# A change to a kernel

A Trainium2 kernel in raw Bass. Each change is traced through the code before it is run; then its result is given, and at the end why.

## The inputs

From the reference program:

~~~python
D_MODEL = 1024
BATCH = 1
SEQ = 512
DEPTH = 1
PLE_DIM = 256
HEAD_DIM = 64
MOBA_HEADS = 8
MOBA_BLOCK = 256
MOBA_TOPK = 3
MOBA_Q_CHUNK = 32
NSA_HEADS = 8
NSA_KV_GROUPS = 2
NSA_HPG = NSA_HEADS // NSA_KV_GROUPS
NSA_CMP_LEN = 32
NSA_CMP_STRIDE = 16
NSA_CMP_HIDDEN = 2 * HEAD_DIM
NSA_SEL_BLOCK = 64
NSA_SEL_TOPN = 16
NSA_WINDOW = 512
NSA_Q_CHUNK = 64
WIN_Q_BLOCK = 128
REL_BUCKETS = 32
REL_MAX_DIST = 128
N_ATTN_HEADS = MOBA_HEADS + NSA_HEADS
MOBA_WIDTH = MOBA_HEADS * HEAD_DIM
NSA_WIDTH = NSA_HEADS * HEAD_DIM
NSA_KV_WIDTH = NSA_KV_GROUPS * HEAD_DIM
NSA_GATE_COLS = 3 * NSA_HEADS
MERGE_COLS = 2 * D_MODEL
IN_SIZES = (MOBA_WIDTH, MOBA_WIDTH, MOBA_WIDTH, NSA_WIDTH) + (NSA_KV_WIDTH,) * 6 + (NSA_GATE_COLS, MERGE_COLS)
IN_COLS = 3 * MOBA_WIDTH + NSA_WIDTH + 6 * NSA_KV_WIDTH + NSA_GATE_COLS + MERGE_COLS
D_FF = 128 * (-(-8 * D_MODEL // (3 * 128)))
CONV_W = 3
RMS_EPS = 1e-6
SCALE = HEAD_DIM ** -0.5
kernel_name = 'hybrid_moba_nsa_convffn_ple'
~~~

The reference program's inputs, by name, type and shape:

~~~text
x: float32 [1, 512, 1024]
p: float32 [1, 1, 512, 256]
rel_bias: float32 [16, 32]
attn_norm: float32 [1, 1024]
w_in: float32 [1, 1024, 4888]
moba_q_gain: float32 [1, 64]
moba_k_gain: float32 [1, 64]
nsa_q_gain: float32 [1, 64]
nsa_k_gain: float32 [1, 3, 64]
cmp_pos_k: float32 [1, 32, 64]
cmp_w1_k: float32 [1, 2048, 128]
cmp_w2_k: float32 [1, 128, 64]
cmp_pos_v: float32 [1, 32, 64]
cmp_w1_v: float32 [1, 2048, 128]
cmp_w2_v: float32 [1, 128, 64]
w_br_moba: float32 [1, 512, 1024]
w_br_nsa: float32 [1, 512, 1024]
w_o: float32 [1, 1024, 1024]
ffn_norm: float32 [1, 1024]
w_up: float32 [1, 1024, 5632]
conv_w: float32 [1, 3, 5632]
conv_b: float32 [1, 5632]
w_down: float32 [1, 2816, 1024]
w_ple_gate: float32 [1, 1024, 1024]
w_ple: float32 [1, 256, 1024]
~~~

## The kernel

This version passes the check below. Parts that the changes do not touch are left out, as marked.

~~~python
import itertools
from contextlib import ExitStack
import numpy as np
import concourse.bass as bass
from concourse import mybir
ALU = mybir.AluOpType
ACT = mybir.ActivationFunctionType
F32 = mybir.dt.float32
F32R = mybir.dt.float32r
I32 = mybir.dt.int32
AX = mybir.AxisListType.X
P = 128
S, D, DH = 512, 1024, 64
NT, KT = S // P, D // P
# ... lines 15 to 20 left out
CW = 384
C_MQ, C_MK, C_NQ, C_KC, C_KS, C_NG, C_MG = 0, 512, 1536, 2048, 2304, 2816, 2840
NPAIR = 8
NGATE = 2 * D // P
EPS = 1e-6
BIG = 1e30
PITCH = 640
NREP = 16
# ... lines 29 to 52 left out
def layer(nc, A, out):
# ... lines 54 to 60 left out
    def ucols(w):
        return {0: 2 * P + 24, 6: 2 * P}.get(w, CW)
# ... lines 63 to 83 left out
    gate_end = {j: t for t, (j, kts) in GATE.items() if kts[-1] == KT - 1}
# ... lines 85 to 104 left out
        for half in range(2):
# ... lines 106 to 146 left out
    RING = 8
    TAIL = [(k, slice(0, S)) for k in range(7)] + [(7, slice(0, 256)), (7, slice(256, 512))]
    x_d = A["x"].rearrange("b (t p) d -> (b t) p d", p=P)
# ... lines 150 to 158 left out
    pl_d = A["w_ple"].rearrange("l (k p) n -> (l k) p n", p=P)
    w1_d = [A["cmp_w1_k"].rearrange("l (c p) h -> p (l c) h", p=P), A["cmp_w1_v"].rearrange("l (c p) h -> p (l c) h", p=P)]
    skew_d = nc.dram_tensor("skew", [16, NREP, PITCH], F32, kind="Internal").ap()
    gate_d = nc.dram_tensor("gates", [NGATE, P, S], F32, kind="Internal").ap()
    y_d = nc.dram_tensor("ys", [NPAIR, P, S], F32, kind="Internal").ap()
    pp_d = nc.dram_tensor("pps", [2 * NT, P, S], F32, kind="Internal").ap()
    with ExitStack() as ctx:
        def sem(n):
            return ctx.enter_context(nc.semaphore(n))
# ... lines 168 to 174 stand in the diff
        def r3(o, a, b, arena=R):
# ... lines 176 to 178 left out
        hTh, hTl = r3(0, KT, S), r3(4096, KT, S)
        Wh, Wl = r3(8192, KT, CW), r3(8192 + KT * CW, KT, CW)
        Gh = [r3(14336, KT, P), r3(7296, KT, P, AR)]
        Gl = [r3(15360, KT, P), r3(8320, KT, P, AR)]
# ... lines 183 to 188 stand in the diff
        KCh, KCl = r3(7168, 2, 32, AR), r3(7232, 2, 32, AR)
# ... lines 190 to 195 left out
        raw = f3(0, KT, CW)
# ... lines 197 to 199 left out
        xnat = f3(4096, NT, D)
        tcmp = f3(6144, 4, S)
        qkv = f3(8192, NT, CW)
# ... lines 203 to 206 left out
        gstage = F[:, 12288:12800]
# ... lines 208 to 211 left out
        rows = f3(9216, 3, P)
# ... lines 213 to 230 left out
        ident = F[:, 12800:12928]
        cst = F[:, 12928:13168]
        gsig = F[:, 13168:13264].rearrange("p (t c) -> p t c", t=NT)
        st = F[:, 13264:13392]
        rq = F[:, 13392:13408]
        ones = F[:, 13408:13536]
# ... lines 237 to 241 left out
        neg8 = st[:, 100:102]
# ... lines 243 to 248 stand in the diff
        x_in = [sem(f"x_in{i}") for i in range(NT)]
        const_in, rbt_in, w2c_in = sem("const_in"), sem("rbt_in"), sem("w2c_in")
        raw0_in = [sem("raw0_in0"), sem("raw0_in1")]
# ... lines 252 to 256 left out
        y_out, g_out = sem("y_out"), sem("g_out")
        y_in = sem("y_in")
# ... lines 259 to 265 stand in the diff
        hT_hi, hT_lo = sem("hT_hi"), sem("hT_lo")
        cst_done = sem("cst_done")
# ... lines 268 to 270 left out
        w_used, gate_filled = sem("w_used"), sem("gate_filled")
        dup_pool, dup_act = sem("dup_pool"), sem("dup_act")
        qkv_done = sem("qkv_done")
        sq_done, ss_done = sem("sq_done"), sem("ss_done")
        guess_done, root_done = sem("guess_done"), sem("root_done")
# ... lines 276 to 282 stand in the diff
        strip_c_clear, strip_c_done, ones_again = sem("strip_c_clear"), sem("strip_c_done"), sem("ones_again")
# ... lines 284 to 305 left out
        tok_sum, rdiag_done, bc_mm, bc_done = sem("tok_sum"), sem("rdiag_done"), sem("bc_mm"), sem("bc_done")
# ... lines 307 to 314 left out
        def wait_weights(eng, w, kt):
            if w == 0:
                eng.wait_ge(w0_lo, kt + 1)
            else:
                eng.wait_ge(w_lo[kt % 2], KT // 2 * (w - 1) + kt // 2 + 1)
# ... lines 320 to 326 stand in the diff
                    eng.wait_ge(w_used, (KT - 1) * (w - 1) + kt + 1)
                else:
                    eng.wait_ge(proj_filled, 4 * w)
        def proj_bank(w, tt):
            if w == 0:
                return (0, 1, 4, 5)[tt]
            if w in (3, 4, 5):
                return 7 * (tt % 2)
            return 6 if w <= 2 and tt % 2 and (w, tt) != (2, 3) else 0
# ... lines 336 to 343 left out
        def vec_bank(w, x):
# ... lines 345 to 352 stand in the diff
            return (n - 4) // 2, (0 if br == "slc" else 1)
# ... lines 354 to 379 left out
            return {"cmp": 0, "slc": 1, "win": 2}[br]
# ... lines 381 to 388 stand in the diff
                        wait_weights(sp, w - 1, kt)
                    if w <= 4:
                        n = w - 1
                        src = win[kt][:, 0:1536].rearrange("p (a c) -> p a c", a=3)[:, :, n * P:(n + 1) * P]
                        sp.dma_start(raw[:, kt, :].rearrange("p (a c) -> p a c", a=3), src).then_inc(raw_in[kt], 16)
                    else:
                        n = w - 5
                        if w == 6:
                            src = win[kt][:, C_NQ:C_NQ + 512].rearrange("p (a b c) -> p a b c", a=2, b=2)[:, :, 1, :]
                            sp.dma_start(raw[:, kt, 0:2 * P].rearrange("p (a c) -> p a c", a=2), src).then_inc(raw_in[kt], 16)
                        else:
                            sp.dma_start(raw[:, kt, 0:P], win[kt][:, C_NQ + n * P:C_NQ + (n + 1) * P]).then_inc(raw_in[kt], 16)
                            g = n // 2
                            src = win[kt][:, C_KS:C_KS + 512].rearrange("p (b v c) -> p v b c", b=2, v=2)
                            dst = raw[:, kt, P:P + 256].rearrange("p (v b c) -> p v b c", v=2, b=2)
                            for v in range(2):
                                sp.dma_start(dst[:, v], src[:, v, :, g * DH:(g + 1) * DH]).then_inc(raw_in[kt], 16)
            def load_strips(n):
                if n >= 2:
                    sp.wait_ge(biased, last_t[n - 2] + 1)
                for e in range(2):
                    h = 2 * n + e
                    src = bass.AP(tensor=skew_d.tensor, offset=h * NREP * PITCH + P - 1, ap=[[PITCH - P // NREP, NREP], [-1, P // NREP], [1, S]])
                    sp.dma_start(strip[:, n % 2, e, :], src).then_inc(strip_in[n % 2], 16)
            def load_gate_weights(j):
# ... lines 414 to 416 left out
                sp.dma_start(graw[:, :, :], A["w_in"].rearrange("l (k p) n -> p (l k) n", p=P)[
                    :, :, C_MG + j * P:C_MG + (j + 1) * P]).then_inc(graw_in, 16)
            def spill_gate(j):
                sp.wait_ge(gate_tanh, j + 1)
                sp.dma_start(gate_d[j], gstage).then_inc(g_out, 16)
# ... lines 422 to 436 stand in the diff
                    sp.wait_ge(w2_lo, c - RING + 1)
                dst = raw2[:, c % RING, :]
                n0, n1 = a * 512, (a + 1) * 512
                src = {"bra": lambda: brm[kt][:, n0:n1], "brb": lambda: brn[kt][:, n0:n1], "wo": lambda: wo_d[kt][:, n0:n1],
                       "ple": lambda: pl_d[kt][:, n0:n1], "dn": lambda: dn_d[kt][:, n0:n1], "pg": lambda: pg_d[kt][:, n0:n1],
                       "up": lambda: up_d[kt][:, :, a * 256:(a + 1) * 256]}[kind]()
# ... lines 443 to 459 stand in the diff
                width = part.shape[1]
                sp.dma_start(skew_d[:, :, c0:c0 + width], part.unsqueeze(1).broadcast_to([16, NREP, width])).then_inc(skew_out, 16)
            spill_gate(0)
            load_unit(2, range(KT))
# ... lines 464 to 550 left out
            for i, (k, cs) in enumerate(TAIL):
                sp.wait_ge(o_done, i + 1)
                ng, tt = k // 4, k % 4
                part = slice(ng * 512 + cs.start, ng * 512 + cs.stop)
# ... lines 555 to 559 left out
        def _(pool):
# ... lines 561 to 586 left out
            def split_chunk(c):
                pool.wait_ge(w2_hi, c + 1)
                pool.tensor_tensor(W2l[:, c % RING, :], raw2[:, c % RING, :], W2h[:, c % RING, :].bitcast(F32),
                                   ALU.subtract).then_inc(w2_lo, 1)
            def scale(t):
# ... lines 592 to 597 left out
                if s["br"] == "own":
                    pool.tensor_scalar(p_, p_, r, 1.0, ALU.mult, ALU.mult).then_inc(scaled, 1)
                else:
                    h = cat(s["br"]) * HN + 2 * (s["n"] - 4) + s["e"]
                    pool.tensor_scalar(p_, p_, r, gsig[:, s["i"], h:h + 1], ALU.mult, ALU.mult).then_inc(scaled, 1)
            def root(w, half, rounds):
# ... lines 604 to 607 left out
                for i in rounds:
                    done = 12 * number + 4 * i
                    pool.tensor_tensor(a, y, y, ALU.mult).then_inc(root_done, 1)
                    pool.wait_ge(root_done, done + 1)
                    pool.tensor_tensor(a, a, v, ALU.mult).then_inc(root_done, 1)
                    pool.wait_ge(root_done, done + 2)
                    pool.tensor_scalar(a, a, -0.5, 1.5, ALU.mult, ALU.add).then_inc(root_done, 1)
                    pool.wait_ge(root_done, done + 3)
# ... lines 616 to 622 stand in the diff
            split_gate(0)
            pool.wait_ge(rbt_in, 16)
            pool.wait_ge(pool_const, 9)
            for b, (lo, hi) in enumerate(bucket_edges()):
                ins = pool.tensor_scalar(rtab[:, S - hi:S - lo], rbt[:, b:b + 1].broadcast_to([16, hi - lo]), -1.0, None, ALU.mult)
            ins.then_inc(rtab_done, 1)
            pool.wait_ge(cst_done, 1)
            for tt in range(2):
                pool.wait_ge(qkv_done, tt + 1)
# ... lines 632 to 671 left out
            pool.memset(ones, 1.0).then_inc(ones_again, 1)
            for c in range(NC):
                if c >= 4:
                    if c == 4:
                        pool.wait_ge(gate_filled, NGATE)
                    if c < RING:
                        pool.wait_ge(yt_hi, 2 * (c - 4) + 1)
                        pool.tensor_tensor(yTl[:, 2 * (c - 4), :], ytmp[:, 2 * (c - 4), :], yTh[:, 2 * (c - 4), :].bitcast(F32),
                                           ALU.subtract).then_inc(yt_lo[0], 1)
# ... lines 681 to 683 left out
                for mg in range(1):
                    for m in range(4):
                        if mg == 0 and c == cidx[("wo", mg, KT - 1)] + 7:
# ... lines 687 to 690 left out
                            else:
                                pool.wait_ge(ssq_done, kt)
# ... lines 693 to 708 stand in the diff
                    act.wait_ge(gsig_tanh, 1)
                if w > 1:
# ... lines 711 to 717 stand in the diff
                    nc.scalar.activation(Wh[:, kt, 0:ucols(w)], raw[:, kt, 0:ucols(w)], ACT.Copy).then_inc(w_hi, 1)
            def squares_tile(w, tt):
                q = (w - 2) * NT + tt
                act.wait_ge(qkv_done, 4 * w + tt + 1)
# ... lines 722 to 725 left out
                nc.scalar.activation(sqt2[:, q % 2, 0:nvec(w) * DH], qkv[:, tt, 0:nvec(w) * DH], ACT.Square).then_inc(sq_done, 1)
            def squares(w):
                k = nvec(w)
                act.wait_ge(qkv_done, 4 * w + 4)
                act.wait_ge(cmp_hidden, 1)
                nc.scalar.activation(sq[:, :, 0:k * DH], qkv[:, :, 0:k * DH], ACT.Square).then_inc(sq_done, 1)
            def vec_high(x):
                act.wait_ge(vec_filled, vec_number(1, x))
                c = column(1, x)
                dst, g = (QQ[0][:, c, :], GQ) if c < 2 else (Kh[:, 0, c - 2, :], GQ + 1)
                nc.scalar.activation(dst, PS[:, vec_bank(1, x), :], ACT.Copy, scale=cst[:, g:g + 1]).then_inc(vec_hi, 1)
            def tile_high(w, tt):
# ... lines 738 to 741 left out
                for v0, v1, kind, sl, g in vec_groups(w):
                    dst = QQ[sl][:, :, q] if kind == "q" else Kh[:, sl, v0 - 2:v1 - 2, q]
                    ins = nc.scalar.activation(dst, PS[:, 1, P * v0:P * v1].rearrange("p (v c) -> p v c", v=v1 - v0), ACT.Copy, scale=cst[:, g:g + 1])
                ins.then_inc(vec_hi, 1)
            def exp(t):
                s = STEPS[t]
                act.wait_ge(biased, t + 1)
                if s["br"] == "cmp":
                    pc = prob[:, t % 4, :].rearrange("p (q c) -> p q c", q=NT)[:, :, 0:2 * 32]
                    nc.scalar.activation(pc, pc, ACT.Exp, scale=-1.0).then_inc(exped, 1)
                else:
                    nk = P * (s["i"] + 1)
                    nc.scalar.activation(prob[:, t % 4, 0:nk], prob[:, t % 4, 0:nk], ACT.Exp, bias=mneg[:, t % 4:t % 4 + 1],
                                         scale=-1.0, accum_out=rsum[:, t % 4:t % 4 + 1]).then_inc(exped, 1)
# ... lines 756 to 766 left out
            def take_probs(t):
# ... lines 768 to 772 left out
                if s["br"] == "cmp":
                    nc.scalar.activation(PT[:, u % 4, 0, :], PS[:, 4 + t % 2, :], ACT.Copy).then_inc(pt_done, 1)
                else:
# ... lines 776 to 785 stand in the diff
                nc.scalar.activation(Gh[j % 2], graw, ACT.Copy).then_inc(g_hi, 1)
            def split_chunk(c):
# ... lines 788 to 790 left out
                if c == 0:
# ... lines 792 to 815 stand in the diff
            take_gate(0)
# ... lines 817 to 831 left out
            act.wait_ge(pool_const, 9)
# ... lines 833 to 978 left out
        def _(dve):
# ... lines 980 to 996 left out
            def rsqrt(y, src, inv_n, wdt, parts=P):
                v, a = st[0:parts, 40:40 + wdt], st[0:parts, 60:60 + wdt]
                first_guess(y, v, a, src, inv_n)
                for _ in range(3):
                    newton(y, v, a)
            def w_high(w, kts):
                for kt in kts:
                    wait_unit(dve, w, kt)
                    nc.vector.tensor_copy(Wh[:, kt, 0:ucols(w)], raw[:, kt, 0:ucols(w)]).then_inc(w_hi, 1)
            def w_low(w, kts):
                c = ucols(w)
                for kt in kts:
                    if kt % 2 == 0:
                        dve.wait_ge(w_hi, KT * w + kt + 1)
                        nc.vector.tensor_tensor(Wl[:, kt, 0:c], raw[:, kt, 0:c], Wh[:, kt, 0:c].bitcast(F32), ALU.subtract).then_inc(w_lo[0], 1)
            def split_unit(w, kts):
                for k0 in kts[::2]:
                    w_high(w, range(k0, k0 + 2))
                    w_low(w, range(k0, k0 + 2))
            def gate_high(j):
                dve.wait_ge(graw_in, 16 * (j + 1))
                if j > 1:
                    dve.wait_ge(gate_filled, j - 1)
                nc.vector.tensor_copy(Gh[j % 2], graw).then_inc(g_hi, 1)
# ... lines 1021 to 1045 stand in the diff
                nc.vector.tensor_copy(tcmp[DH:P, x, 0:S - 1], PS[DH:P, vec_bank(0, x), 1:S]).then_inc(tcmp_b, 1)
# ... lines 1047 to 1052 stand in the diff
                k, q = nvec(w), (w - 2) * NT + tt
                dve.wait_ge(sq_done, q + 2)
                nc.vector.reduce_sum(ss[:, k * tt:k * (tt + 1)], sqt2[:, q % 2, 0:k * DH].rearrange("p (v c) -> p v c", v=k), AX).then_inc(ss_done, 1)
            def norm_first():
# ... lines 1057 to 1062 stand in the diff
                for half in range(2):
                    v = slice(half, 4, 2)
                    for a in range(2):
                        ins = nc.vector.tensor_tensor(qn[:, :, v, a * DH:(a + 1) * DH], i[:, :, v, :],
                                                      r[:, :, v].unsqueeze(3).broadcast_to([P, NT, 2, DH]), ALU.mult)
                    ins.then_inc(norm_done, 1)
            def guess(w, half):
                c = slice(8 * half, 8 * half + 8)
                dve.wait_ge(ss_done, NT * (w - 2) + 2 * half + 2)
                if w > 2:
                    dve.wait_ge(norm_done, norm_number(w - 1, 2 * half + 1))
                first_guess(rq[:, c], st[:, 40:56][:, c], st[:, 60:76][:, c], ss[:, c], 1.0 / DH, guess_done)
            def normalise(w, tt):
# ... lines 1076 to 1081 left out
                nc.vector.tensor_tensor(o, i, r, ALU.mult).then_inc(norm_done, 1)
# ... lines 1083 to 1091 left out
            def tile_low(w, tt):
                q = slice(P * tt, P * (tt + 1))
                dve.wait_ge(vec_hi, vec_number(w, tt) - 4)
                for v0, v1, kind, sl, g in vec_groups(w):
                    r0 = DH if kind == "q" else 0
                    hi = QQ[sl][r0:P, :, q] if kind == "q" else Kh[:, sl, v0 - 2:v1 - 2, q]
                    dst = hi if kind == "q" else Kl[:, sl, v0 - 2:v1 - 2, q]
# ... lines 1099 to 1101 left out
            def bias(t):
# ... lines 1103 to 1109 left out
                if s["br"] != "cmp":
                    nk = P * (i + 1)
                    nc.vector.tensor_tensor_reduce(out=prob[:, t % 4, 0:nk], in0=PS[:, 2 + t % 2, 0:nk], in1=strip[:, n % 2, e, S - nk:S],
                                                   scale=1.0, scalar=3e38, op0=ALU.add, op1=ALU.min,
                                                   accum_out=mneg[:, t % 4:t % 4 + 1]).then_inc(biased, 1)
# ... lines 1115 to 1160 left out
            for g in range(2):
                ins = nc.vector.scalar_tensor_tensor(out=KCl[:, g, 0:NCMP], in0=PS[:, cmp_bank["turned"], 32 * g:32 * g + NCMP], scalar=cst[:, GQ + 3:GQ + 4],
                                                     in1=KCh[:, g, 0:NCMP].bitcast(F32), op0=ALU.mult, op1=ALU.subtract)
# ... lines 1164 to 1168 left out
            for t in range(T + LAG):
                n, k, w = (STEPS[t]["n"], STEPS[t]["k"], STEPS[t]["n"] + 2) if t < T else (NPAIR, 0, 0)
                if t < T:
# ... lines 1172 to 1177 stand in the diff
                    tile_low(*TURN[t - 1])
# ... lines 1179 to 1184 left out
                for j, end in gate_end.items():
# ... lines 1186 to 1189 left out
                if T - 2 <= t < T + 1:
                    m = 2 * (t - T + 2) + 1
                    dve.wait_ge(yt_hi, m + 1)
                    nc.vector.tensor_tensor(yTl[:, m, :], ytmp[:, m, :], yTh[:, m, :].bitcast(F32), ALU.subtract).then_inc(yt_lo[1], 1)
# ... lines 1194 to 1201 left out
            nc.vector.tensor_tensor(yTl[:, 7, :], PS[:, 6, :], yTh[:, 7, :].bitcast(F32), ALU.subtract).then_inc(y_evac, 1)
# ... lines 1203 to 1273 left out
            for mg in range(2):
                for m in range(4):
                    i = 4 * mg + m
                    dve.wait_ge(chunk_done, cidx[("dn", mg, NF - 1)] + 1)
                    nc.vector.tensor_tensor(x1T[:, i, :], PS[:, 4 * mg + m, :], x1T[:, i, :], ALU.add).then_inc(x2_done, 1)
                for kt in range(4 * mg, 4 * mg + 4):
                    dve.wait_ge(x2_hi, kt + 1)
                    nc.vector.tensor_tensor(h2l[:, kt, :], x1T[:, kt, :], h2h[:, kt, :].bitcast(F32), ALU.subtract).then_inc(x2_lo, 1)
# ... lines 1282 to 1284 left out
            for i, (k, cs) in enumerate(TAIL):
# ... lines 1286 to 1288 left out
                nc.vector.scalar_tensor_tensor(out=thb[:, k % 4, cs], in0=thb[:, k % 4, cs], scalar=1.0, in1=ppb[:, k % 4, cs],
                                               op0=ALU.add, op1=ALU.mult).then_inc(th_mul, 1)
# ... lines 1291 to 1293 left out
                nc.vector.tensor_tensor(o, o, thb[:, k % 4, cs], ALU.add).then_inc(o_done, 1)
        @block.tensor
        def _(pe):
# ... lines 1297 to 1300 left out
            def turn_consts():
                pe.wait_ge(const_in, 16 * 11)
# ... lines 1303 to 1317 stand in the diff
                    before = 4 * w + tt - (1 if w > 5 or (w, tt) in ((2, 3), (3, 0)) else 2)
# ... lines 1319 to 1328 stand in the diff
                        ins.then_inc(w_used, 1)
# ... lines 1330 to 1346 left out
            def turn_tile(w, tt):
                pe.wait_ge(vec_lo, vec_number(w, tt) - 5)
                pe.wait_ge(norm_done, norm_number(w, tt))
                for v in range(4):
                    ins = nc.tensor.transpose(PS[:, 1, P * v:P * (v + 1)], qn[:, tt, v, :], ident)
                ins.then_inc(vec_filled, 1)
            def gate(j, kts=range(KT)):
# ... lines 1354 to 1360 stand in the diff
                        pe.wait_ge(qkv_done, 4 * j + 4)
                for kt in kts:
                    if kt == 4:
                        pe.wait_ge(g_lo[1], j + 1)
                    ins = three(PS[:, 7, :], Gh[j % 2][:, kt, :], Gl[j % 2][:, kt, :], hTh[:, kt, :], hTl[:, kt, :], kt == 0, kt == KT - 1)
                if kts[-1] == KT - 1:
                    ins.then_inc(gate_filled, 1)
# ... lines 1368 to 1374 stand in the diff
                    ins = nc.tensor.matmul(PS[:, cmp_bank["hidden"] + kv, 0:62].rearrange("p (g n) -> p g n", g=2), wt, o[:, :, c, :],
                                           start=(c == 0), stop=(c == 15))
                ins.then_inc(cmp_hidden, 1)
# ... lines 1378 to 1384 stand in the diff
                        ins = nc.tensor.matmul(PS[0:NCMP, cmp_bank["out"], o:o + DH], hid[:, 62 * kv + 31 * g:62 * kv + 31 * (g + 1)], w2c[:, kv, :],
                                               start=True, stop=True)
                ins.then_inc(cmp_out, 1)
            def turn_compressed_keys():
                pe.wait_ge(kcn_done, 1)
                for g in range(2):
                    ins = nc.tensor.transpose(PS[:, cmp_bank["turned"], 32 * g:32 * g + NCMP], kcn[0:NCMP, g, :], ident[0:NCMP, 0:NCMP])
                ins.then_inc(cmp_turned, 1)
            def scores(t):
# ... lines 1394 to 1410 left out
                else:
                    ks, ke = kslot(n, e, s["br"])
# ... lines 1413 to 1435 left out
            def values(t):
# ... lines 1437 to 1441 left out
                if opening:
                    pe.wait_ge(v_done, min(n + 1, 5) if n < 6 else 6)
                    if n == 0:
                        pe.wait_ge(qkv_done, 4 * 2 + 2)
# ... lines 1446 to 1455 left out
                ins.then_inc(pv_done, 1)
# ... lines 1457 to 1469 stand in the diff
                                        kt == 0, kt == KT - 1)
                            if kt == KT - 1:
# ... lines 1472 to 1484 stand in the diff
                if tt == 3:
# ... lines 1486 to 1523 left out
            def turn_p():
                pe.wait_ge(p_in, 16 * NT)
                pe.wait_ge(brB_done, 8)
                for k in range(2):
                    for tt in range(NT):
                        ins = nc.tensor.transpose(PS[:, 6 + k, P * tt:P * (tt + 1)], p_nat[:, 2 * tt + k, :], ident)
                    ins.then_inc(p_tr, 1)
            def token_sums():
# ... lines 1532 to 1534 left out
                for tt in range(NT):
                    nc.tensor.matmul(PS[:, 4, tt:tt + 1], sumsq[:, P * tt:P * (tt + 1)], ones[:, 0:1], start=True, stop=False)
# ... lines 1537 to 1543 stand in the diff
            def turn_x2(half):
                pe.wait_ge(x2_done, 4 * half + 4)
                for tt in range(NT):
                    for kt in range(4):
                        ins = nc.tensor.transpose(PS[:, 4 * half + tt, P * kt:P * (kt + 1)], x1T[:, 4 * half + kt, P * tt:P * (tt + 1)], ident)
                    ins.then_inc(x2_tr, 1)
            for c in range(NC):
# ... lines 1551 to 1572 left out
                if kind == "bra":
                    pe.wait_ge(yt_lo[kt % 2], kt // 2 + 1)
# ... lines 1575 to 1581 stand in the diff
                elif kind == "brb":
# ... lines 1583 to 1681 left out
~~~

## The check

Each version is built for the chip and then run in the instruction-level simulator with its race detector on. The run must end, and the outputs must be finite and agree with the reference within bounds. A version can fail by a data race, a semaphore race, a deadlock, NaN or inf, wrong values, a read of memory that it has not written, or a refusal by the build. The simulator fills memory that was never written with NaN and refuses most reads of bytes that still belong to an earlier tile.

## Change 1, to the kernel above

~~~diff
--- before.py
+++ after.py
@@ -168,7 +168,7 @@
         R = ctx.enter_context(nc.sbuf_tensor("split_arena", [P, 16384], F32R))
         F = ctx.enter_context(nc.sbuf_tensor("plain_arena", [P, 14280], F32))
         with ExitStack() as attention:
-            AF = attention.enter_context(nc.sbuf_tensor("attention_plain", [P, 10496], F32))
+            AF = attention.enter_context(nc.sbuf_tensor("attention_plain", [P, 11008], F32))
             AR = attention.enter_context(nc.sbuf_tensor("attention_split", [P, 9344], F32R))
         L = ctx.enter_context(nc.sbuf_tensor("late_arena", [P, 22528], F32R))
         PS = ctx.enter_context(nc.psum_tensor("banks", [P, 8, 512], F32))
@@ -183,6 +183,9 @@
         PT = AF[:, 0:8192].rearrange("p (u j q) -> p u j q", u=4, j=NT)
         V = AF[:, 8192:10240].rearrange("p (s t c) -> p s t c", s=4, t=NT)
         VC = AF[:, 10240:10496].rearrange("p (g c) -> p g c", g=2)
+        rstd_row = AF[:, 10496:11008]
+        square_out = AF[:, 0:4096].rearrange("p (t c) -> p t c", t=NT)
+        rstd_diag = AF[:, 4096:4608]
         QQ = [r3(o, 2, S, AR) for o in (0, 1024, 2048)]
         Kh = AR[:, 3072:5120].rearrange("p (s e q) -> p s e q", s=2, e=2)
         Kl = AR[:, 5120:7168].rearrange("p (s e q) -> p s e q", s=2, e=2)
@@ -243,6 +246,7 @@
         mneg, rsum = st[:, 0:4], st[:, 4:8]
         rsum_c, mneg_c = st[:, 104:112], st[:, 112:120]
         ssx = st[:, 16:20]
+        rstd = st[:, 80:84]
         ss = st[:, 20:36]
         s_k = st[:, 36:38]
         CONVB, POSK, POSV, GQ, CONVW = 16, 60, 76, 92, 98
@@ -259,7 +263,7 @@
         pool_const = sem("pool_const")
         rtab_done = sem("rtab_done")
         x_sq = sem("x_sq")
-        h_nat = sem("h_nat")
+        rstd_done, rstd_spread, rstd_row_done = sem("rstd_done"), sem("rstd_spread"), sem("rstd_row_done")
         proj_filled, vec_filled = sem("proj_filled"), sem("vec_filled")
         cst_turned, x_turned = sem("cst_turned"), sem("x_turned")
         cmp_hidden, cmp_out, cmp_turned = sem("cmp_hidden"), sem("cmp_out"), sem("cmp_turned")
@@ -276,7 +280,7 @@
         norm_done = sem("norm_done")
         vec_hi, vec_lo = sem("vec_hi"), sem("vec_lo")
         v_done = sem("v_done")
-        gate_tanh = sem("gate_tanh")
+        gate_scaled, gate_tanh = sem("gate_scaled"), sem("gate_tanh")
         gsig_tanh = sem("gsig_tanh")
         tcmp_a, tcmp_b = sem("tcmp_a"), sem("tcmp_b")
         bp_done = sem("bp_done")
@@ -320,7 +324,6 @@
         def wait_unit(eng, w, kt):
             if w == 0:
                 eng.wait_ge(raw0_in[kt // 4], 32)
-                eng.wait_ge(x_sq, NT)
             else:
                 eng.wait_ge(raw_in[kt], 16 * sum(udmas(v) for v in range(w + 1)))
                 if kt < KT - 1:
@@ -345,8 +348,10 @@
             return 4 if w <= 1 and x % 2 else 1
         def vec_number(w, x):
             return vec_base[w] + x + 1
-        def turn_bank(kt):
-            return 2 + kt % 6
+        def turned_part(half, kt):
+            k = 8 * half + kt
+            b = 2 + k // 2 % 6
+            return PS[:, b, 256 * (k % 2):256 * (k % 2) + 256]
         def kslot(n, e, br):
             if n < 4:
                 return n % 2, e
@@ -381,8 +386,15 @@
         block = ctx.enter_context(nc.Block())
         @block.sync
         def _(sp):
-            for tt in range(NT):
-                sp.dma_start(xnat[:, tt, :], x_d[tt]).then_inc(x_in[tt], 16)
+            wk = A["w_in"].rearrange("l (k p) n -> p (l k) n", p=P)
+            for half in range(2):
+                for tt in range(2 * half, 2 * half + 2):
+                    sp.dma_start(xnat[:, tt, :], x_d[tt]).then_inc(x_in[tt], 16)
+                if half == 0:
+                    for part in range(2):
+                        ks = slice(4 * part, 4 * part + 4)
+                        sp.dma_start(raw[:, ks, 0:256], wk[:, ks, C_KC:C_KC + 256]).then_inc(raw0_in[part], 16)
+                        sp.dma_start(raw[:, ks, 256:280], wk[:, ks, C_NG:C_NG + 24]).then_inc(raw0_in[part], 16)
             def load_unit(w, kts):
                 for kt in kts:
                     if w > 0:
@@ -422,15 +434,6 @@
             def spill_y(n):
                 sp.wait_ge(y_evac, n + 1)
                 sp.dma_start(y_d[n], ystage).then_inc(y_out, 16)
-            cw = A["conv_w"].rearrange("l w (r c) -> (l w r) c", c=P)
-            blocks = [(rows[0:8, 0, :], A["attn_norm"].rearrange("l (r c) -> (l r) c", c=P)),
-                      (rows[8:16, 0, :], A["ffn_norm"].rearrange("l (r c) -> (l r) c", c=P)),
-                      (rows[CONVB:CONVB + 44, 0, :], A["conv_b"].rearrange("l (r c) -> (l r) c", c=P)),
-                      (rows[POSK:POSK + 16, 0, :], A["cmp_pos_k"].rearrange("l (r a) c -> (l r) (a c)", a=2)),
-                      (rows[POSV:POSV + 16, 0, :], A["cmp_pos_v"].rearrange("l (r a) c -> (l r) (a c)", a=2)),
-                      (rows[:, 1, :], cw[0:P, :]), (rows[0:4, 2, :], cw[P:P + 4, :])]
-            for dst, src in blocks:
-                sp.dma_start(dst, src).then_inc(const_in, 16)
             def load_chunk(c):
                 kind, a, kt = CHUNKS[c]
                 if c >= RING:
@@ -443,17 +446,13 @@
                 if kind == "up":
                     dst = dst.rearrange("p (h c) -> p h c", h=2)
                 sp.dma_start(dst, src).then_inc(raw2_in[c % RING], 16)
-            wk = A["w_in"].rearrange("l (k p) n -> p (l k) n", p=P)
-            for half in range(2):
-                ks = slice(4 * half, 4 * half + 4)
-                sp.dma_start(raw[:, ks, 0:256], wk[:, ks, C_KC:C_KC + 256]).then_inc(raw0_in[half], 16)
-                sp.dma_start(raw[:, ks, 256:280], wk[:, ks, C_NG:C_NG + 24]).then_inc(raw0_in[half], 16)
             load_gate_weights(0)
             for v, nm in enumerate(("cmp_w2_k", "cmp_w2_v")):
                 sp.dma_start(w2c[:, v, :], A[nm].rearrange("l k n -> (l k) n")).then_inc(w2c_in, 16)
-            sp.wait_ge(x_turned, KT)
+            load_unit(1, range(KT))
+            sp.wait_ge(x_turned, 2 * KT)
+            sp.wait_ge(x_sq, NT)
             sp.dma_start(w1k, w1_d[0]).then_inc(w1k_in, 16)
-            load_unit(1, range(KT))
             load_gate_weights(1)
             sp.wait_ge(rtab_done, 1)
             for c0, part in ((0, rtab), (S, masked)):
@@ -616,7 +615,6 @@
                     pool.tensor_tensor(y, y, a, ALU.mult).then_inc(root_done, 1)
                     if i < 2:
                         pool.wait_ge(root_done, done + 4)
-            pool.wait_ge(h_nat, 2 * NT)
             for kt in range(KT):
                 pool.wait_ge(w_hi, kt + 1)
                 pool.tensor_tensor(Wl[:, kt, 0:ucols(0)], raw[:, kt, 0:ucols(0)], Wh[:, kt, 0:ucols(0)].bitcast(F32), ALU.subtract).then_inc(w0_lo, 1)
@@ -693,16 +691,27 @@
                                 pool.tensor_tensor(sumsq, sumsq, sqt[:, kt % 2, :], ALU.add).then_inc(ssq_done, 1)
         @block.scalar
         def _(act):
+            cw = A["conv_w"].rearrange("l w (r c) -> (l w r) c", c=P)
+            blocks = [(rows[0:8, 0, :], A["attn_norm"].rearrange("l (r c) -> (l r) c", c=P)),
+                      (rows[8:16, 0, :], A["ffn_norm"].rearrange("l (r c) -> (l r) c", c=P)),
+                      (rows[CONVB:CONVB + 44, 0, :], A["conv_b"].rearrange("l (r c) -> (l r) c", c=P)),
+                      (rows[POSK:POSK + 16, 0, :], A["cmp_pos_k"].rearrange("l (r a) c -> (l r) (a c)", a=2)),
+                      (rows[POSV:POSV + 16, 0, :], A["cmp_pos_v"].rearrange("l (r a) c -> (l r) (a c)", a=2)),
+                      (rows[:, 1, :], cw[0:P, :]), (rows[0:4, 2, :], cw[P:P + 4, :])]
+            for dst, src in blocks:
+                act.dma_start(dst, src).then_inc(const_in, 16)
             for r0, n, src in ((GQ, 1, A["moba_q_gain"]), (GQ + 1, 1, A["moba_k_gain"]), (GQ + 2, 1, A["nsa_q_gain"]),
                                (GQ + 3, 3, A["nsa_k_gain"].rearrange("l b c -> (l b) c"))):
                 act.dma_start(rows[r0:r0 + n, 0, :].rearrange("r (a c) -> r a c", a=2),
                               src.unsqueeze(1).broadcast_to([n, 2, DH])).then_inc(const_in, 16)
             act.dma_start(rbt, A["rel_bias"]).then_inc(rbt_in, 16)
-            for tt in (0, 1, 3):
+            def square_x(tt):
                 act.wait_ge(x_in[tt], 16)
-                nc.scalar.activation(R[:, 8192 + tt * D:8192 + (tt + 1) * D], xnat[:, tt, :], ACT.Square, accum_out=ssx[:, tt:tt + 1]).then_inc(x_sq, 1)
+                nc.scalar.activation(square_out[:, tt, :], xnat[:, tt, :], ACT.Square, accum_out=ssx[:, tt:tt + 1]).then_inc(x_sq, 1)
             def take_proj(w, tt):
                 act.wait_ge(proj_filled, 4 * w + tt + 1)
+                if w == 0:
+                    act.wait_ge(rstd_done, 1)
                 if w == 1:
                     act.wait_ge(dup_pool, 1)
                     act.wait_ge(dup_act, 1)
@@ -711,7 +720,7 @@
                     act.wait_ge(norm_done, 2 if w == 2 else norm_number(w - 1, tt))
                     if w < 7 and tt == 0:
                         act.wait_ge(v_done, w - 1)
-                nc.scalar.activation(qkv[:, tt, 0:ucols(w)], PS[:, proj_bank(w, tt), 0:ucols(w)], ACT.Copy).then_inc(qkv_done, 1)
+                nc.scalar.activation(qkv[:, tt, 0:ucols(w)], PS[:, proj_bank(w, tt), 0:ucols(w)], ACT.Copy, scale=rstd[:, tt:tt + 1]).then_inc(qkv_done, 1)
             def w_high(w, kts):
                 for kt in kts:
                     wait_unit(act, w, kt)
@@ -776,10 +785,8 @@
                     nc.scalar.activation(PT[:, u % 4, 0:i + 1, P * i:P * (i + 1)],
                                          PS[:, 4 + t % 2, 0:P * (i + 1)].rearrange("p (j q) -> p j q", j=i + 1), ACT.Copy).then_inc(pt_done, 1)
             def take_gate(j):
-                act.wait_ge(gate_filled, j + 1)
-                if j > 0:
-                    act.wait_ge(g_out, 16 * j)
-                nc.scalar.activation(gstage, PS[:, 7, :], ACT.Tanh, scale=0.5).then_inc(gate_tanh, 1)
+                act.wait_ge(gate_scaled, j + 1)
+                nc.scalar.activation(gstage, gstage, ACT.Tanh, scale=0.5).then_inc(gate_tanh, 1)
             def gate_high(j):
                 act.wait_ge(graw_in, 16 * (j + 1))
                 act.wait_ge(gate_filled, j - 1)
@@ -792,24 +799,38 @@
                     act.wait_ge(proj_filled, 4 * W_UNITS)
                     act.wait_ge(vec_filled, vec_number(W_UNITS - 1, 3))
                 nc.scalar.activation(W2h[:, c % RING, :], raw2[:, c % RING, :], ACT.Copy).then_inc(w2_hi, 1)
-            w_high(0, range(KT))
+            def h_high(half, kt):
+                k = KT * half + kt
+                act.wait_ge(x_turned, k + 1)
+                nc.scalar.activation(hTh[:, kt, 256 * half:256 * half + 256], turned_part(half, kt), ACT.Copy, scale=cst[:, kt:kt + 1]).then_inc(hT_hi, 1)
             act.wait_ge(cst_turned, 3)
             nc.scalar.activation(cst[:, 0:CONVW + P + 4], PS[:, 0, 0:CONVW + P + 4], ACT.Copy).then_inc(cst_done, 1)
+            square_x(0)
             act.wait_ge(cst_done, 1)
+            for kt in range(3):
+                h_high(0, kt)
             for kt in range(KT):
-                act.wait_ge(x_turned, kt + 1)
-                nc.scalar.activation(hTh[:, kt, :], PS[:, turn_bank(kt), :], ACT.Copy, scale=cst[:, kt:kt + 1]).then_inc(hT_hi, 1)
+                w_high(0, range(kt, kt + 1))
+                if kt + 3 < KT:
+                    h_high(0, kt + 3)
+            square_x(2)
+            for kt in range(KT):
+                h_high(1, kt)
             for tt in range(NT):
                 if tt >= 2:
                     act.wait_ge(proj_filled, tt + 1)
+                    act.wait_ge(rstd_done, 1)
                     for a in range(2):
                         ins = nc.scalar.activation(qn[:, tt, :, a * DH:(a + 1) * DH],
-                                                   PS[:, proj_bank(0, tt), 0:256].rearrange("p (v c) -> p v c", v=4), ACT.Copy)
+                                                   PS[:, proj_bank(0, tt), 0:256].rearrange("p (v c) -> p v c", v=4), ACT.Copy,
+                                                   scale=rstd[:, tt:tt + 1])
                     if tt == 3:
                         ins.then_inc(dup_act, 1)
                 take_proj(0, tt)
             act.wait_ge(qkv_done, 4)
             nc.scalar.activation(gsig, qkv[:, :, 256:280], ACT.Tanh, scale=0.5).then_inc(gsig_tanh, 1)
+            act.wait_ge(rstd_spread, 1)
+            nc.scalar.activation(rstd_row, PS[:, 6, :], ACT.Copy).then_inc(rstd_row_done, 1)
             for x in range(4):
                 act.wait_ge(vec_filled, x + 1)
                 nc.scalar.activation(tcmp[0:DH, x, :], PS[0:DH, vec_bank(0, x), :], ACT.Copy).then_inc(tcmp_a, 1)
@@ -1021,25 +1042,38 @@
             def gate_low(j):
                 dve.wait_ge(g_hi, j + 1)
                 nc.vector.tensor_tensor(Gl[j % 2][:, 0:4, :], graw[:, 0:4, :], Gh[j % 2][:, 0:4, :].bitcast(F32), ALU.subtract).then_inc(g_lo[0], 1)
-            dve.wait_ge(x_in[2], 16)
-            nc.vector.tensor_tensor_reduce(out=R[:, 8192 + 2 * D:8192 + 3 * D], in0=xnat[:, 2, :], in1=xnat[:, 2, :], scale=1.0, scalar=0.0,
-                                           op0=ALU.mult, op1=ALU.add, accum_out=ssx[:, 2:3]).then_inc(x_sq, 1)
+            def square_x(tt):
+                dve.wait_ge(x_in[tt], 16)
+                nc.vector.tensor_tensor_reduce(out=square_out[:, tt, :], in0=xnat[:, tt, :], in1=xnat[:, tt, :], scale=1.0, scalar=0.0,
+                                               op0=ALU.mult, op1=ALU.add, accum_out=ssx[:, tt:tt + 1]).then_inc(x_sq, 1)
+            def h_low(half):
+                for kt in range(KT):
+                    q = slice(256 * half, 256 * half + 256)
+                    dve.wait_ge(hT_hi, KT * half + kt + 1)
+                    nc.vector.scalar_tensor_tensor(out=hTl[:, kt, q], in0=turned_part(half, kt), scalar=cst[:, kt:kt + 1],
+                                                   in1=hTh[:, kt, q].bitcast(F32), op0=ALU.mult, op1=ALU.subtract).then_inc(hT_lo, 1)
+            def gate_scale(j):
+                dve.wait_ge(gate_filled, j + 1)
+                if j > 0:
+                    dve.wait_ge(g_out, 16 * j)
+                nc.vector.tensor_tensor(gstage, PS[:, 7, :], rstd_row, ALU.mult).then_inc(gate_scaled, 1)
+            square_x(1)
+            dve.wait_ge(cst_done, 1)
+            h_low(0)
+            square_x(3)
+            h_low(1)
+            gate_high(0)
+            gate_low(0)
             dve.wait_ge(x_sq, NT)
-            rsqrt(st[:, 80:84], ssx, 1.0 / D, 4)
-            for half in range(2):
-                for tt in range(NT):
-                    part = xnat[:, tt, half * 512:(half + 1) * 512]
-                    nc.vector.tensor_scalar(part, part, st[:, 80 + tt:81 + tt], None, ALU.mult).then_inc(h_nat, 1)
-            dve.wait_ge(cst_done, 1)
+            rsqrt(rstd, ssx, 1.0 / D, 4)
             dve.wait_ge(pool_const, 4)
-            for kt in range(KT):
-                dve.wait_ge(hT_hi, kt + 1)
-                nc.vector.scalar_tensor_tensor(out=hTl[:, kt, :], in0=PS[:, turn_bank(kt), :], scalar=cst[:, kt:kt + 1],
-                                               in1=hTh[:, kt, :].bitcast(F32), op0=ALU.mult, op1=ALU.subtract).then_inc(hT_lo, 1)
+            for tt in range(NT):
+                ins = nc.vector.tensor_scalar(rstd_diag[:, tt * P:(tt + 1) * P], ident, rstd[:, tt:tt + 1], None, ALU.mult)
+                if tt == 0:
+                    ins.then_inc(rstd_done, 1)
+            ins.then_inc(rdiag_done, 1)
             for c in (GQ, GQ + 2):
                 link(nc.vector.tensor_scalar(cst[:, c:c + 1], cst[:, c:c + 1], -(DH ** -0.5), None, ALU.mult))
-            gate_high(0)
-            gate_low(0)
             split_unit(1, range(KT))
             for x in range(4):
                 dve.wait_ge(tcmp_a, x + 1)
@@ -1047,6 +1081,8 @@
             dve.wait_ge(gsig_tanh, 1)
             link(nc.vector.tensor_scalar(gsig, gsig, 0.5, 0.5, ALU.mult, ALU.add))
             nc.vector.memset(gsig[0:CMP_LEN - 1, 0, 0:HN], 0.0)
+            dve.wait_ge(rstd_row_done, 1)
+            gate_scale(0)
             gate_high(1)
             gate_low(1)
             def sums(w, tt):
@@ -1057,6 +1093,7 @@
                 dve.wait_ge(sq_done, 1)
                 link(nc.vector.reduce_sum(ss.rearrange("p (t v) -> p t v", t=NT), sq.rearrange("p t (v c) -> p t v c", v=4), AX))
                 rsqrt(rq[:, 0:16], ss, 1.0 / DH, 16)
+                gate_scale(1)
                 dve.wait_ge(cmp_hidden, 2)
                 r = rq[:, 0:16].rearrange("p (t v) -> p t v", t=NT)
                 i = qkv[:, :, 0:2 * P].rearrange("p t (v c) -> p t v c", v=4)
@@ -1172,6 +1209,9 @@
                     bias(t)
                 if 1 <= t <= T:
                     invert(t - 1)
+                for j, end in gate_end.items():
+                    if t == end + 1:
+                        gate_scale(j)
                 for done in proj_end(t):
                     sums(*done)
                 if t - 1 in TURN:
@@ -1303,15 +1343,21 @@
                 pe.wait_ge(pool_const, 4)
                 for k, (o0, nr) in enumerate(((0, CONVW), (CONVW, P), (CONVW + P, 4))):
                     nc.tensor.transpose(PS[:, 0, o0:o0 + nr], rows[0:nr, k, :], ident[0:nr, 0:nr]).then_inc(cst_turned, 1)
-            def turn_input(kt):
-                if kt == 0:
-                    pe.wait_ge(pool_const, 4)
-                if kt >= 6:
-                    pe.wait_ge(hT_lo, kt - 5)
+            def turn_input(tt):
+                half = tt // 2
+                pe.wait_ge(x_in[tt], 16)
+                for kt in range(KT):
+                    if half and kt >= 4:
+                        pe.wait_ge(hT_lo, kt - 3)
+                    ins = nc.tensor.transpose(turned_part(half, kt)[:, P * (tt % 2):P * (tt % 2 + 1)], xnat[:, tt, P * kt:P * (kt + 1)], ident)
+                    if tt % 2:
+                        ins.then_inc(x_turned, 1)
+            def spread_rstd():
+                pe.wait_ge(rdiag_done, 1)
+                pe.wait_ge(hT_lo, KT + 4)
                 for tt in range(NT):
-                    pe.wait_ge(h_nat, NT * (kt // 4) + tt + 1)
-                    ins = nc.tensor.transpose(PS[:, turn_bank(kt), P * tt:P * (tt + 1)], xnat[:, tt, P * kt:P * (kt + 1)], ident)
-                ins.then_inc(x_turned, 1)
+                    ins = nc.tensor.matmul(PS[:, 6, P * tt:P * (tt + 1)], ones, rstd_diag[:, P * tt:P * (tt + 1)], start=True, stop=True)
+                ins.then_inc(rstd_spread, 1)
             def project(w, tt, kts=range(KT)):
                 c = ucols(w)
                 if kts[0] == 0:
@@ -1319,10 +1365,9 @@
                     if before >= 0:
                         pe.wait_ge(qkv_done, before + 1)
                     if w in (3, 4, 5) and tt == 1:
-                        pe.wait_ge(gate_tanh, w)
+                        pe.wait_ge(gate_scaled, w)
                 for kt in kts:
                     wait_weights(pe, w, kt)
-                    pe.wait_ge(hT_lo, kt + 1)
                     t_ = slice(P * tt, P * (tt + 1))
                     ins = three(PS[:, proj_bank(w, tt), 0:c], hTh[:, kt, t_], hTl[:, kt, t_], Wh[:, kt, 0:c], Wl[:, kt, 0:c], kt == 0, kt == KT - 1)
                     if tt == NT - 1 and kt < KT - 1:
@@ -1354,7 +1399,7 @@
                 if kts[0] == 0:
                     pe.wait_ge(g_lo[0], j + 1)
                     if j:
-                        pe.wait_ge(gate_tanh, j)
+                        pe.wait_ge(gate_scaled, j)
                     if j == 2:
                         pe.wait_ge(vc_done, 1)
                     if j in (3, 4, 5):
@@ -1368,7 +1413,7 @@
             def compress(kv):
                 pe.wait_ge(w1k_in, 16 * (kv + 1))
                 pe.wait_ge(bp_done, kv + 1)
-                pe.wait_ge(hT_lo, KT)
+                pe.wait_ge(hT_lo, 2 * KT)
                 o = bp[:, kv, 0:992].rearrange("p (g l n) -> p g l n", g=2, l=16)
                 for c in range(16):
                     wt = w1k[:, c, :]
@@ -1378,7 +1423,7 @@
             def compress_out():
                 pe.wait_ge(hid_done, 2)
                 pe.wait_ge(w2c_in, 32)
-                pe.wait_ge(gate_tanh, 2)
+                pe.wait_ge(gate_scaled, 2)
                 for kv in range(2):
                     for g in range(2):
                         o = (2 * kv + g) * DH
@@ -1457,13 +1502,16 @@
             def warm(count):
                 pe.wait_ge(pool_const, 4)
                 for _ in range(count):
-                    nc.tensor.matmul(PS[:, 7, 0:P], ones, ones, start=True, stop=True)
+                    nc.tensor.matmul(PS[:, 1, 0:P], ones, ones, start=True, stop=True)
             def project_first():
                 pe.wait_ge(cst_done, 1)
                 for pair in ((0, 1), (2, 3)):
                     for kt in range(KT):
+                        if pair[0] == 0 and kt == 6:
+                            turn_input(2)
+                            turn_input(3)
                         wait_weights(pe, 0, kt)
-                        pe.wait_ge(hT_lo, kt + 1)
+                        pe.wait_ge(hT_lo, KT * (pair[0] // 2) + kt + 1)
                         for tt in pair:
                             t_ = slice(P * tt, P * (tt + 1))
                             ins = three(PS[:, proj_bank(0, tt), 0:ucols(0)], hTh[:, kt, t_], hTl[:, kt, t_], Wh[:, kt, 0:ucols(0)], Wl[:, kt, 0:ucols(0)],
@@ -1472,13 +1520,14 @@
                                 ins.then_inc(proj_filled, 1)
                         if pair[1] == NT - 1 and kt < KT - 1:
                             ins.then_inc(w_used, 1)
-            warm(20)
+            warm(12)
             turn_consts()
-            warm(16)
-            for kt in range(KT):
-                turn_input(kt)
+            turn_input(0)
+            turn_input(1)
+            warm(8)
             project_first()
             gate(0)
+            spread_rstd()
             for x in range(4):
                 turn_vector(0, x)
             for tt in range(NT):
@@ -1537,7 +1586,7 @@
                     ins = nc.tensor.matmul(PS[:, 4, tt:tt + 1], sqt[:, 3, P * tt:P * (tt + 1)], ones[:, 0:1], start=False, stop=True)
                 ins.then_inc(tok_sum, 1)
             def spread():
-                pe.wait_ge(rdiag_done, 1)
+                pe.wait_ge(rdiag_done, 2)
                 for tt in range(NT):
                     ins = nc.tensor.matmul(PS[:, 4, P * tt:P * (tt + 1)], ones, rdiag[:, P * tt:P * (tt + 1)], start=True, stop=True)
                 ins.then_inc(bc_mm, 1)
@@ -1575,7 +1624,7 @@
                     act_h, act_l = yTh[:, kt, :], yTl[:, kt, :]
                     b0 = 0
                     if a == 0 and kt == 0:
-                        pe.wait_ge(gate_tanh, NGATE)
+                        pe.wait_ge(gate_scaled, NGATE)
                         pe.wait_ge(biased, T)
                     if a == 1 and kt == 0:
                         pe.wait_ge(brA_done, 4)
~~~

### Trace

**1. Hunks in order.**
- AF grows from 10496 to 11008 columns. New views: `rstd_row` (10496:11008), `square_out` (0:4096), `rstd_diag` (4096:4608).
- `rstd = st[:, 80:84]` now lives through every projection.
- `h_nat` goes. `rstd_done`, `rstd_spread`, `rstd_row_done` and `gate_scaled` arrive.
- `wait_unit` loses its wait on `x_sq`.
- `turn_bank` becomes `turned_part`: 256 columns, two parts per bank, banks 2 to 7.
- SP loads x and unit 0 interleaved. `load_unit(1)` moves ahead of w1k. Constants move to the ACT queue.
- Pool loses the wait on `h_nat`.
- ACT squares tiles 0 and 2, scales projections by `rstd`, interleaves `h_high` with `w_high`, and copies `rstd_row` from bank 6. Its tanh works in place.
- DVE squares tiles 1 and 3, runs `h_low(0)` and `h_low(1)`, builds the diagonal and runs `gate_scale`.
- PE transposes by token tile, adds `spread_rstd`, and moves warm matmuls to bank 1. `spread` waits for `rdiag_done` 2.

**2. Space.** AF+AR is 11008+9344 = 20352 columns. L has 22528 and is allocated after the `attention` stack closes. R+F+L is 65536+57120+90112 = 212768 bytes per partition against about 208 KiB, and this sum is unchanged. It fits. AR starts 512 columns later under L; L's views are left out, so that overlay stays open.

**3. Removed waits on squares.** Squares used to go to R[8192:12288], inside `Wh`/`Wl` (8192:14336). They now go to AF[0:4096], so the `wait_unit` wait on `x_sq` and Pool's `h_nat` wait lose their object. The printed overlay on `square_out` is `PT`, written by the attention steps, whose inputs follow `rstd`, itself behind `dve.wait_ge(x_sq, NT)`. No printed line races here.

**4. SP reorder.** `load_unit(1)` first waits for `w0_lo` kt+1. Pool raises it after ACT's `w_high(0)`, which needs `raw0_in` 32 (two DMAs per half) and no later SP work. There is no cycle. The w1k load waits for `x_turned` 16 and `x_sq` 4, so both kinds of xnat reader are finished.

**5. Startup cycle?** ACT runs `h_high(0,0..2)`, then alternates. PE's `project_first` at kt=0 needs `w0_lo` 1 and `hT_lo` 1. At kt=6 it runs `turn_input(2)` and `(3)`, giving `x_turned` 9 to 16. ACT's `h_high(1,·)` follows `square_x(2)`, and DVE's `h_low(1)` follows `square_x(3)`; neither waits for `proj_filled`. Pair (2,3) needs `hT_lo` 9 to 16. The chain moves. `const_in` still totals 7+4 = 11 DMAs.

**6. Bank map.** With k = 8·half+kt and b = 2+(k//2)%6:
- half 0: kt 0,1 in bank 2; 2,3 in bank 3; 4,5 in bank 4; 6,7 in bank 5;
- half 1: kt 0,1 in bank 6; 2,3 in bank 7; 4,5 in bank 2; 6,7 in bank 3.

Is reuse at kt=4 of half 1 too early, with `pe.wait_ge(hT_lo, kt - 3)` asking for only 1? PE already passed `hT_lo` 6 at kt=5 of `project_first`, so banks 2 and 3 are finished. Pair (2,3) writes banks 4 and 5 after `hT_lo` 9, which covers all of half 0. `gate(0)` writes bank 7 after `hT_lo` 16. Reuse across halves is ordered.

**7. Inside one bank, first use.** `turn_input(1)` at kt=0 writes PS[:,2,128:256] and increments `x_turned` to 1. The next PE instruction, kt=1, writes PS[:,2,384:512]. ACT's `h_high(0,0)` waits only `act.wait_ge(x_turned, k + 1)`, thus 1, and reads PS[:,2,0:256]. Does another wait put it after kt=1? `cst_done` follows `turn_consts`, which precedes both transposes, and `square_x(0)` waits for x only. Nothing orders the kt=1 write with that read. The addresses differ, but bank and partitions are the same.

**8. Two readers.** After `hT_hi` 1, DVE's `h_low(0)` reads PS[:,2,0:256]. ACT goes on to `h_high(0,1)`, waiting only for `x_turned` 2, and reads PS[:,2,256:512]. No semaphore runs from `hT_lo` back to ACT. The pair recurs at kt 2/3, 4/5 and 6/7; in half 1, kt=0/1 does the same in bank 6 and 6/7 in bank 3. The Trainium skill's PSUM page says that any two engines on one bank and quadrant at once collide, reads against reads and disjoint columns included, and asks for semaphores by bank. The removed code gave each kt a whole bank and reused it behind `hT_lo`. DVE's surviving `tcmp` copy also waits on `tcmp_a`, although its partitions differ from ACT's. By bank, steps 7 and 8 are unordered.

**9. rstd.** `rsqrt` starts after `x_sq` 4. `rstd_done` rides the first diagonal instruction, which reads `rstd`. ACT waits for it before the tt=2 duplicates and in `take_proj(0, ·)`. The diagonal is four 128-column blocks, and `ones` times it puts rstd[token] in every row. `rdiag_done` reaches 1 here, and the late increment makes 2, as `spread` now expects. Other users of `st[:, 80:84]`, if any, are left out.

**10. Bank 6 after the spread.** `proj_bank(1,1)` is 6, and `project(1,1)` waits for `qkv_done` 4, not `rstd_row_done`. Could it overwrite the row before ACT's copy? PE first runs four `turn_vector(0,x)` on banks 1 and 4. Reuse at x=2 would need `tcmp` progress, which ACT issues after the copy, but that wait is left out. This stays open, without a finding.

**11. Gate.** DVE waits for `gate_filled` j+1 and `g_out` 16j, multiplies bank 7 by `rstd_row` into `gstage`; ACT's tanh waits for `gate_scaled` j+1, the spill for `gate_tanh`. Each stage has its predecessor. PE now waits for `gate_scaled` in place of `gate_tanh` to reuse bank 7 after a gate, since DVE is now the reader of the gate's result. The operands are one PSUM and one SBUF tensor, which is legal.

**12. Arithmetic.** A per-token factor commutes with the projection, so scaling `qkv`, the ACT-made `qn` and the gates gives the same values up to rounding. Pool's duplicates start after `qkv_done`.

**13. Weighing.** No printed line gives a deadlock or wrong arithmetic. The earliest fault is the shared bank in steps 7 and 8: ACT against PE, then ACT against DVE, with no semaphore between. It is expected to be reported as a bank conflict. If accesses were compared by bytes alone, the columns are disjoint and the change would likely pass, which leaves real doubt. Step 10 and the shifted AR are lesser risks.

Verdict before the run: it fails with a data race (chance of passing: 42 in 100).

### Result

The version failed with a data race.

~~~text
PsumBankConflict: PSUM bank conflict (core 0): Activation READ(banks) and the earlier PE WRITE(banks) both use PSUM bank 2, partitions 0-31, and nothing orders them: the earlier instruction is PE instruction #25 and engine Activation is only synchronized with PE instructions through #24.
Prior Instruction I-5651 :  PE Matmult out=[dt.float32@banks_set+1408:[[4096, 128], [1, 128]]] in=[dt.float32@plain_arena_set+12800:[[14280, 128], [1, 128]], dt.float32@plain_arena_set+5248:[[14280, 128], [1, 128]]] start_tensor_calc=True stop_tensor_calc=True is_transpose=True tile_size=(128, 128) tile_position=(0, 0)  update:S[x_turned]++1
Current Instruction I-1875 : ACT Activation wait:S[x_turned]>=1 out=[dt.float32r@split_arena_set:[[16384, 128], [1, 256]]] in=[dt.float32@banks_set+1024:[[4096, 128], [1, 256]], 0, dt.float32@plain_arena_set+12928:[[14280, 128], [1, 1]], 0] func=ActivationFunctionType.Copy  update:S[hT_hi]++1
~~~

## Trying a fix

Step 7 found it: PE #25 is the kt=1 transpose ending bank 2 (second x_turned increment), while h_high(0,0) waits for 1, through #24. Step 8's ACT/DVE reads need ordering too. Waiting for the bank's pair of parts on both sides mends every bank, keeping the layout.

~~~diff
--- before.py
+++ after.py
@@ -802,5 +802,5 @@
             def h_high(half, kt):
                 k = KT * half + kt
-                act.wait_ge(x_turned, k + 1)
+                act.wait_ge(x_turned, (k | 1) + 1)
                 nc.scalar.activation(hTh[:, kt, 256 * half:256 * half + 256], turned_part(half, kt), ACT.Copy, scale=cst[:, kt:kt + 1]).then_inc(hT_hi, 1)
             act.wait_ge(cst_turned, 3)
@@ -1050,5 +1050,5 @@
                 for kt in range(KT):
                     q = slice(256 * half, 256 * half + 256)
-                    dve.wait_ge(hT_hi, KT * half + kt + 1)
+                    dve.wait_ge(hT_hi, (KT * half + kt | 1) + 1)
                     nc.vector.scalar_tensor_tensor(out=hTl[:, kt, q], in0=turned_part(half, kt), scalar=cst[:, kt:kt + 1],
                                                    in1=hTh[:, kt, q].bitcast(F32), op0=ALU.mult, op1=ALU.subtract).then_inc(hT_lo, 1)
~~~

ACT reads a bank after both PE transposes, and DVE after both ACT reads. The highest counts are 16, which both semaphores reach, and w_high(0) needs only raw loads, so no cycle appears. Reuse of banks 2 and 3 follows hT_lo 6, which PE passed at kt=5. The remaining risk is a hidden second fault: left-out overlays, bank 6 after the spread, or the order of gate_scale against the left-out take_gate calls. Chance of passing: 66 in 100.

The patched version passed the check.

The run confirms both waits together; it tested neither alone, and the patched version was not run on a chip. This cures the fault: every read of a shared bank is now ordered by bank. It gives up ACT's first read during the bank's last transpose, and DVE's first read beside ACT's second. "after both PE transposes" miscounts: four transposes write a bank, and the last two raise `x_turned`. `pe.wait_ge(hT_lo, kt - 3)` still leans on the earlier wait for 6; no mend is needed.

## Why change 1 failed

The deciding rule is in the message and the Trainium skill's PSUM page: engines collide by bank and quadrant, not by address. Before the change each kt had a whole bank, written by four transposes before the one increment, and ACT's read came before DVE's through `hT_hi`. On a chip the skill page gives `PSUM_COLLISION` and wrong data if the accesses overlap in time, disjoint columns included; whether they overlap here was not run on a chip.

The trace in hindsight. The verdict was right, and step 7 named the exact pair.

Step 8's ACT and DVE conflict was not reported, since the run stopped earlier; the patched version removes it through the paired `hT_hi` wait. Its list for half 1 is only partial: kt=2/3 in bank 7 and 4/5 in bank 2 share banks too.

Step 13's doubt about comparing by bytes alone is settled: the check compares bank and partitions. Steps 2, 9 and 10 left doubts on unprinted lines: the overlay under L, other users of `st[:, 80:84]`, and bank 6 after the spread. The patched version keeps that code, so the check found no fault there.

To carry over. When a change packs two separately signalled pieces into one PSUM bank on the same 32-partition quadrant, check that every two accesses to it by different engines are ordered, in either order: a TensorE write against a reader, and two reading engines against each other, even where the columns are disjoint.
